# A change to a kernel

A Trainium2 kernel in Tile. Each change is traced through the code before it is run; then its result is given, and at the end why.

## The inputs

From the reference program:

~~~python
D_MODEL = 1024
BATCH = 1
SEQ = 256
DEPTH = 1
CTX_LEN = 256
GRID_W = 64
EPS = 1e-6
ATT_HEADS = 8
ATT_KV_HEADS = 2
ATT_GROUP = ATT_HEADS // ATT_KV_HEADS
HEAD_DIM = 128
ROPE_PAIRS_PER_AXIS = HEAD_DIM // 4
ROPE_THETA = 10000.0
Q_BLOCK = 128
GLA_HEADS = 4
GLA_DK = 64
GLA_DV = 128
GLA_RANK = 16
GLA_TAU = 16.0
GLA_CHUNK = 64
HY_WIDTH = 512
HY_ORDER = 2
HY_BANDS = 16
HY_EMB = 1 + 2 * HY_BANDS
HY_FFN = 64
HY_DECAY_SLOW = -math.log(1e-2) / 1.5
HY_DECAY_FAST = -math.log(1e-2) / 0.3
N_EXPERTS = 16
N_GROUPS = 4
EXPERTS_PER_GROUP = N_EXPERTS // N_GROUPS
TOP_K = 2
D_EXPERT = 512
N_BRANCH = 3
ATT_Q_W = ATT_HEADS * HEAD_DIM
ATT_KV_W = ATT_KV_HEADS * HEAD_DIM
GLA_K_W = GLA_HEADS * GLA_DK
GLA_V_W = GLA_HEADS * GLA_DV
KV_SPLITS = (ATT_KV_W, ATT_KV_W, GLA_K_W, GLA_V_W, 2 * GLA_RANK)
REST_SPLITS = (ATT_Q_W, GLA_K_W, GLA_V_W, 3 * HY_WIDTH, N_BRANCH * D_MODEL)
N_KV_COLS = sum(KV_SPLITS)
N_IN = N_KV_COLS + sum(REST_SPLITS)
DEPTH_2 = 2
PLE_DIM = 256
def setup_inputs(seed=0):
    out = dict(first_inputs(seed))
    for name, value in second_inputs(seed + 1).items():
        if name != "x":
            out[name + "_2"] = value
    return out
def setup_inputs(seed=0):
    import zlib
    import numpy as np
    out = dict(_drawn_inputs(seed))
    spreads = {}
    factors = {'q_norm_g': 8.0,
     'k_norm_g': 8.0,
     'gla_ba': 8.0,
     'gla_norm_g': 5.134,
     'hy_conv_b': 4.454,
     'hy_pos_b1': 8.0,
     'hy_sin_freq': 8.0,
     'hy_pos_b2': 5.719,
     'hy_decay': 2.85,
     'ab_q_norm_2': 8.0,
     'ab_kv_norm_2': 8.0,
     'c_subln_2': 8.0,
     'ffn_conv_b_2': 8.0}
    for name, (base, spread) in spreads.items():
        noise = np.random.default_rng([zlib.crc32(name.encode()), seed]).standard_normal(out[name].shape)
        drawn = base * np.exp(spread * noise) if base else spread * noise
        out[name] = jnp.asarray(drawn.astype(out[name].dtype))
    for name, factor in factors.items():
        out[name] = (out[name] * factor).astype(out[name].dtype)
    return out
~~~

## The kernel

This version passes the check below. Parts that the changes do not touch are left out, as marked.

~~~python
import math
from contextlib import ExitStack
import numpy as np
import concourse.bass as bass
import concourse.tile as tile
from concourse import mybir
F32 = mybir.dt.float32
F32R = mybir.dt.float32r
I32 = mybir.dt.int32
AF = mybir.ActivationFunctionType
OP = mybir.AluOpType
AX = mybir.AxisListType.X
PSUM = bass.MemoryType.PSUM
N = 256
D = 1024
CAP = 64
N_EXP = 16
# ... lines 18 to 20 left out
CGROUPS = {
    "base": "ident ones up ones16 slots tri invf_a invf_b",
    "pick": "pick",
    "gla": "incl_f incl_b suf_f suf_b low ind",
# ... lines 25 to 30 left out
def shape_constants():
# ... lines 32 to 34 left out
    same = (s // 64) == (t // 64)
# ... lines 36 to 42 left out
    one["low"] = s > t
# ... lines 44 to 47 left out
    for k in ("incl_f", "incl_b", "suf_f", "suf_b", "low", "up", "ind"):
        one[k] = one[k] * sixteenth
    one["ones16"] = np.ones((128, 128)) / 16
    one["slots"] = np.tile(np.arange(64)[None, :] / 16 + 1, (128, 1))
# ... lines 52 to 89 left out
    cols, groups, at, n = {}, {}, [], 0
    for g, names in CGROUPS.items():
        start = n
        for k in names.split():
            v = np.asarray(one[k], dtype=f32)
            cols[k] = (g, slice(n - start, n - start + v.shape[1]))
            at.append(v)
            n += v.shape[1]
        groups[g] = slice(start, n)
# ... lines 99 to 101 left out
def pack(w, kt, cols):
    k, m = w.shape
# ... lines 104 to 107 left out
def lay_out(I):
# ... lines 109 to 114 left out
    ak = w_in[:, 0:256].reshape(D, 2, 128)[:, :, eo].reshape(D, 256)
    aq = w_in[:, 1312:2336].reshape(D, 8, 128)[:, :, eo].reshape(D, 1024)
# ... lines 117 to 129 left out
    out["moe_gu"] = np.concatenate([pack(np.concatenate([wg[e], wu[e]], 1), 2, 1024) for e in range(N_EXP)], 0)
    down = np.concatenate([pack(wd[e], 2, 1024) for e in range(N_EXP)], 0)
# ... lines 132 to 141 left out
    out["c_qk"] = pack(cw[:, :2048].reshape(D, 2, 4, 256).transpose(0, 2, 1, 3).reshape(D, 2048), 4, 512)
# ... lines 143 to 163 left out
    out["par"] = np.ascontiguousarray(np.concatenate([par[k] for k, _ in PAR], 1))
# ... lines 165 to 189 left out
def offsets(spec):
    out, n = {}, 0
    for k, w in spec:
        out[k] = slice(n, n + w)
# ... lines 194 to 198 left out
def stream_order():
    o = []
    def add(name, lo, hi, kt, cols, cut="k"):
        for i in range(lo, hi):
            o.append((name, i, kt, cols, cut))
# ... lines 204 to 232 left out
    for e in range(N_EXP):
        add("moe_gu", 4 * e, 4 * e + 4, 2, 1024, None)
        if e > 1 and e % 2 == 0 or e == N_EXP - 1:
# ... lines 236 to 257 left out
            if j in range(1, 9):
                add(f"ffn_down{i}", j - 1, j, 2, 1024)
        add(f"ffn_down{i}", 8, 11, 2, 1024)
        add(f"ple_gate{i}", 0, 4, 4, 512)
    return o
# ... lines 263 to 269 stand in the diff
AHEAD = {None: 3, "last": 5}
MOD2_BRG = {(b, j) for b in range(3) for j in range(4) if (b, j) < (2, 2)}
MOD2_BR = {(b, j) for b in range(2) for j in range(2 if b else 4)}
NEAR = 4
WHOLE = {1, 3}
class Clocked:
# ... lines 276 to 279 left out
    def __getattr__(self, name):
# ... lines 281 to 283 left out
        def call(*args, **kw):
            aps = [x for x in (*args, *kw.values()) if hasattr(x, "tensor") and hasattr(x, "shape")]
            k = self.kind
            n = math.prod(aps[0].shape[1:])
# ... lines 288 to 290 left out
            else:
                if "in_" in kw or len(aps) > 1:
                    n = max(n, math.prod(aps[1].shape[1:]))
# ... lines 294 to 311 left out
    def add(self, gen, beside=None):
        self.jobs.append([gen, max(Clocked.now["S"], Clocked.now["V"]) + 0.15, beside])
        return gen
# ... lines 315 to 333 left out
def program(ctx, tc, A, out, dump=None):
# ... lines 335 to 337 left out
    sb = ctx.enter_context(tc.tile_pool(name="sb", bufs=1))
    pp = ctx.enter_context(tc.tile_pool(name="pp", bufs=8, space=PSUM))
    V, S, G, P = nc.vector, nc.scalar, nc.gpsimd, nc.tensor
    V, S, P = Clocked(V, "V"), Clocked(S, "S"), Clocked(P, "P")
    Clocked.now.update(P=0.0, S=0.0, V=0.0)
    Clocked.there.clear()
    uid = [0]
    def T(shape, name, dt=F32, tag=None):
        n = 4
        for s in shape[1:]:
            n *= s
        if tag is None:
            for t, lim in (("us", 128), ("uh", 512), ("u1", 1024), ("u2", 2048), ("u4", 4096), ("u8", 8192)):
                if n <= lim:
                    tag = t
                    break
        uid[0] += 1
        t = sb.tile(list(shape), dt, tag=tag, bufs=BUFS.get(tag, 1), name=f"{name}{uid[0]}")
        return t
    def T2(shape, name):
        n = 4 * math.prod(shape[1:])
        if n > 4096:
            return T(shape, name + "H", F32R), T(shape, name + "L", F32R)
        t = T([shape[0], 2, *shape[1:]], name, F32R)
        return t[:, 0], t[:, 1]
    def PS(name="ps"):
        uid[0] += 1
        t = pp.tile([128, 512], F32, tag="ps", bufs=8, name=f"{name}{uid[0]}")
        return t
    def mm3(ps, aH, aL, bH, bL, start, stop):
        P.matmul(ps, aH, bH, start=start, stop=False)
        P.matmul(ps, aH, bL, start=False, stop=False)
        P.matmul(ps, aL, bH, start=False, stop=stop)
    def split(h, l, src):
        S.activation(h, src, AF.Copy)
        V.tensor_tensor(l, src, h, op=OP.subtract)
    def bcast(ap, cols):
        return bass.AP(tensor=ap.tensor, offset=ap.offset, ap=[[0, 128], [1, cols]])
    def rsqrt(v, n, tag="us"):
        y = T([128, n], "rs", tag=tag)
        a = T([128, n], "rsa", tag=tag)
        V.tensor_scalar(y.bitcast(I32), v.bitcast(I32), -0.5, 1597463007.0, op0=OP.mult, op1=OP.add)
        for _ in range(3):
# ... lines 381 to 384 left out
    def rsqrt1(v, eps, n=1, between=()):
        w, y, a = (T([128, 1], "rs") for _ in range(3))
# ... lines 387 to 389 left out
        for _ in range(3):
            if between:
                between.pop(0)()
# ... lines 393 to 396 left out
    pieces = [(i, u) for i, o in enumerate(order) for u in range(PIECES.get(o[4], 1))]
    raws, halves = {}, {}
    pos = {"raw": 0, "split": 0, "take": 0}
    def load(depth=None):
        at = order[pieces[min(pos["take"], len(pieces) - 1)][0]]
        at = "last" if at[0][:8] == "ffn_down" and at[1] >= LAST else at[0]
        while pos["raw"] < len(order):
            i = pos["raw"]
            name, b, kt, cols, _ = order[i]
            if len(raws) >= (depth or (RAW_MOE + 2 if at[:3] == name[:3] == "moe" else RAW.get(at, RAW[None]))):
                break
            if len(raws) >= RAW_MOE + 2:
                raws[i] = [T([128, cols], "raw", tag="u4") for _ in range(kt)]
                for k, t in enumerate(raws[i]):
                    nc.sync.dma_start(t, A[name][b][:, k * cols:k * cols + cols])
            else:
                t = T([128, kt, cols], "raw", tag="u8")
                nc.sync.dma_start(t.rearrange("p k c -> p (k c)"), A[name][b])
                raws[i] = t if name[:3] != "moe" else [t[:, k] for k in range(kt)]
            pos["raw"] += 1
# ... lines 417 to 422 left out
    def stream(depth=0):
        load()
        here = pieces[min(pos["take"], len(pieces) - 1)][0]
        depth = depth or ahead_of(*order[here][:2])
        while order[here][0] not in ("mod1", "moe_gu", "moe_down") and pos["split"] < len(pieces) and len(halves) <= depth:
# ... lines 428 to 431 left out
            if cut is not None:
# ... lines 433 to 440 left out
                halves[i, u] = T2(list(w.shape), "w")
                split(*halves[i, u], w)
                if u == n - 1:
                    raws.pop(i)
                    load()
            pos["split"] += 1
    def take(name, b, u=0):
# ... lines 448 to 451 left out
        return halves.pop((i, u)) if order[i][4] is not None else raws.pop(i)
    side = Side()
    def lin_tok(name, first, nk, xs, mts, cols, evac, sub=None, cut=2, hold=0, ready=None):
        ps = {m: PS() for m in mts}
        at, n, kept = 0, nk * cut, []
        def go(m, w, at, last):
            c = sub.get(m, cols) if sub else cols
            kt = w[0].shape[1]
# ... lines 460 to 464 left out
            side.tick()
        for i in range(n):
            if i == 0 and ready:
                ready(mts[0])
            w = take(name, first + i // cut, i % cut)
# ... lines 470 to 473 left out
            at += w[0].shape[1]
# ... lines 475 to 481 left out
    def lin_two(name, xs, evac, ready):
        ps = {(n, m): PS() for n in range(2) for m in range(2)}
        for part in ((0, 1, 2, 3, 4, 5), (6, 7)):
            kept = []
            for m in range(2):
                for j, i in enumerate(part):
# ... lines 488 to 499 left out
    def lin_feat(wh, wl, j, x, ps):
        kt = wh.shape[1]
        c = slice(j * 128, j * 128 + 128)
# ... lines 503 to 505 left out
    def feat_block(name, b, x, per=1):
        for u in range(2):
            wh, wl = take(name, b, u)
            for j in range(per):
# ... lines 510 to 513 left out
                side.tick()
# ... lines 515 to 517 left out
    def load_consts(g, eng):
        sp = CSPAN[g]
        t = T([128, sp.stop - sp.start], "c_" + g, tag={"base": "c_base", "win": "u4"}.get(g))
        eng.dma_start(t, A["cdata"][:, sp])
# ... lines 522 to 527 left out
    def load_x(name):
        xc.append(T([128, 2, D], name))
# ... lines 530 to 532 left out
    fl = {k: T(shape, k, tag=tag) for k, shape, tag in (
# ... lines 534 to 538 left out
    load_consts("pick", G)
    load_consts("base", nc.sync)
    G.memset(fl["decay"], 0.0)
    G.dma_start(fl["decay"][0:128:32], A["decay"].rearrange("o (q c) -> (o q) c", q=4))
    S.dma_start(fl["skip"], A["skip"])
    rows = {}
    def load_row(name, eng=S):
        cols, n = ROWS[name]
        t = T([128, n], name)
        eng.dma_start(t, bcast(A[name], n))
# ... lines 549 to 551 left out
    load(4)
# ... lines 553 to 561 left out
    def sin_of(dst, src, n, parts):
        k = T([parts, n], "sk")
        r = src
        magic = 12582912.0
        V.tensor_scalar(k, src, 1 / (2 * math.pi), magic, op0=OP.mult, op1=OP.add)
        V.tensor_scalar(k, k, magic, None, op0=OP.subtract)
# ... lines 568 to 572 left out
    def hy_filters():
# ... lines 574 to 578 left out
        dH, dL = T2([128, 512], "dr")
        S.activation(dH, drow, AF.Copy)
        for i, w in enumerate((w1, w2)):
# ... lines 582 to 590 left out
            if i == 0:
                V.tensor_tensor(dL, drow, dH, op=OP.subtract)
# ... lines 593 to 598 left out
        ex = [T([128, 2048], "ex") for _ in range(2)]
# ... lines 600 to 604 left out
        for m in range(2):
# ... lines 606 to 611 left out
            if m == 0:
                G.memset(f[0:1, :, 1, :], 0.0)
# ... lines 614 to 616 left out
            V.tensor_tensor(O_[m], f[:, :, 0], f[:, :, 1], op=OP.subtract)
# ... lines 618 to 628 left out
        sp = st["spec"] = [T([128, 2, 2, 512], "spec") for _ in range(2)]
        def spectrum(w, src, base):
            for o in range(2):
                for ft in range(2):
                    ps = PS()
                    for m in range(2):
                        P.matmul(ps, fwd[:, m, base + ft * 128:base + ft * 128 + 128], src[m][:, o], start=m == 0, stop=m == 1)
# ... lines 636 to 641 left out
        ps = PS()
# ... lines 643 to 664 left out
    hyf = side.add(hy_filters())
# ... lines 666 to 671 left out
    def normed(i):
        src, ss = xc[i], T([128, 2], "ss")
        for m in range(2):
            j = T([128, D], "junk")
            S.activation(j, src[:, m], AF.Square, accum_out=ss[:, m:m + 1])
# ... lines 677 to 682 left out
    def turned(i):
        t = T([128, 8, 256], "xnT")
        for k2 in range(4):
# ... lines 686 to 707 left out
        for _ in range(STEPS1[k]):
# ... lines 709 to 725 left out
        for k2 in range(0, 10, 2):
# ... lines 727 to 734 left out
    for k2, _ in enumerate(modulated(0)):
        stream(k2 + 0.5)
        for _ in range(STEPS2[k2]):
# ... lines 738 to 761 left out
    def attention():
# ... lines 763 to 786 left out
        for m in range(2):
            src = aq[:, m].rearrange("p (h d) -> p h d", h=8)
# ... lines 789 to 808 left out
        for m in range(4):
            src = kv[:, m, :256].rearrange("p (h d) -> p h d", h=2)
# ... lines 811 to 825 left out
        banks, probs, pts = {}, {}, {}
# ... lines 827 to 847 left out
        def turn(h):
            pt = pts[h] = T([128, 4, 2, 128], "pT")
            for m in range(2):
                ps = PS()
                e, _ = probs.pop((h, m))
# ... lines 853 to 895 left out
    ps = PS()
# ... lines 897 to 900 left out
    def gla():
# ... lines 902 to 913 left out
        for i2 in (1, 0):
# ... lines 915 to 921 left out
            for i, (ps, t) in enumerate(zs):
                S.activation(t, t, AF.Ln, bias=1.0)
                V.scalar_tensor_tensor(las[:, i2, i], ps, 0.0, t, op0=OP.min, op1=OP.subtract)
# ... lines 925 to 929 left out
        for i in range(2):
            ps = PS()
            P.matmul(ps[:, :256], C("low"), cla[:, i, :256], start=True, stop=i == 1)
# ... lines 933 to 939 left out
            V.tensor_tensor(e, e, cgk[:, i].unsqueeze(1).to_broadcast([128, 2, 256]), op=OP.mult)
        ps = PS()
        for i in range(2):
            for dp in range(4):
                c = (i * 4 + dp) * 2
                P.matmul(ps[:, c:c + 2], la[:, i, dp * 128:dp * 128 + 128], C("ind"), start=True, stop=True)
# ... lines 946 to 949 left out
        for d in range(2):
            Sf = states[d] = T([128, 2, 256], "S")
            ps = PS()
            for p in range(2):
                for i in range(2):
                    c = slice(d * 256 + p * 128, d * 256 + p * 128 + 128)
                    v = slice(p * 256, p * 256 + 256)
# ... lines 957 to 962 left out
        first = [True, True]
        def add_o(h, rows, i, p, lhs, rhs, stop):
            P.matmul(po[h][rows, (2 * i + p) * 128:(2 * i + p) * 128 + 128], lhs, rhs, start=first[h], stop=stop)
            first[h] = False
        def direction(d):
            w = "fb"[d]
            for i in ((0, 1), (1, 0))[d]:
                cols = slice(d * 256, d * 256 + 256)
# ... lines 971 to 990 left out
                def added(r):
                    ps = PS()
                    q = slice(r * 64, r * 64 + 64)
                    for p in range(2):
                        v = slice(p * 256, p * 256 + 256)
# ... lines 996 to 1000 left out
                for p in range(2):
                    for h in range(2):
                        q = slice(h * 64, h * 64 + 64)
                        P.matmul(pa2[h][:, p * 128:p * 128 + 128], kT[q, p], qT[q, p], start=True, stop=True)
                for h in range(2):
                    V.copy_predicated(attb[:, d, h:4:2], mk[:, d].unsqueeze(1).to_broadcast([128, 2, 128]),
                                      pa2[h][:, :256].rearrange("p (h t) -> p h t", h=2))
                adds = added(order[0])
                for n, r in enumerate(order):
# ... lines 1010 to 1017 left out
                    if n == 0:
                        for p in range(2):
                            for h in range(2):
                                add_o(h, slice(0, 128), i, p, attb[:, d, 2 * p + h], gv[:, i, p * 256 + h * 128:p * 256 + h * 128 + 128], False)
                    t = slice(r * 64, r * 64 + 64)
                    for p in range(2):
                        for h in range(2):
                            q = slice(h * 64, h * 64 + 64)
# ... lines 1026 to 1034 left out
        V.tensor_tensor(gog.rearrange("p m (h d) -> p (m h) d", d=128), gog.rearrange("p m (h d) -> p (m h) d", d=128),
                        gain.unsqueeze(1).to_broadcast([128, 8, 128]), op=OP.mult)
        yH, yL = T2([128, 4, 256], "yg")
        st["ygla"] = (yH, yL)
        ys = []
        for h in range(2):
# ... lines 1041 to 1048 left out
            V.tensor_tensor(y, o3, r.unsqueeze(2).to_broadcast([128, 4, 128]), op=OP.mult)
# ... lines 1050 to 1053 left out
        for h2 in range(2):
            ps = PS()
            for a in range(2):
                for i in range(2):
                    P.transpose(ps[:, a * 256 + i * 128:a * 256 + i * 128 + 128], ys[a][:, 2 * i + h2], ident)
            split(yH[:, 2 * h2:2 * h2 + 2], yL[:, 2 * h2:2 * h2 + 2], ps.rearrange("p (a t) -> p a t", a=2))
# ... lines 1060 to 1066 left out
    def hyena_cols():
# ... lines 1068 to 1070 left out
        for b in range(6):
# ... lines 1072 to 1079 left out
            side.tick()
        st["uc"] = uc
    def hyena():
# ... lines 1083 to 1087 left out
        fH, fL = T2([128, 2, 512], "fwd")
        split(fH, fL, C("fwd").rearrange("p (m f) -> p m f", m=2))
        invH, invL = T2([128, 4, 256], "inv")
        split(invH, invL, C("inv").rearrange("p (k t) -> p k t", k=4))
        zH, zL = T2([128, 2, 512], "z")
# ... lines 1093 to 1103 left out
        for o in range(2):
            YH, YL = T2([128, 4, 512], "Y")
            sp = st["spec"][o]
            sC, sD = sp[:, 0], sp[:, 1]
            for ft in range(2):
                pr, pi = PS(), PS()
                for ps, b in ((pr, 0), (pi, 256)):
                    for m in range(2):
                        c = slice(b + ft * 128, b + ft * 128 + 128)
# ... lines 1113 to 1116 left out
                V.tensor_tensor(a, a, b, op=OP.subtract)
# ... lines 1118 to 1126 left out
            if o == 0:
                zH, zL = T2([128, 2, 512], "z")
                for m in range(2):
                    ps = PS()
                    for k in range(4):
                        c = slice(m * 128, m * 128 + 128)
# ... lines 1133 to 1137 left out
            else:
                yH, yL = T2([128, 4, 256], "yh")
                st["yhy"] = (yH, yL)
                for c2 in range(2):
                    ps = PS()
                    for a in range(2):
                        c = slice((2 * c2 + a) * 128, (2 * c2 + a) * 128 + 128)
# ... lines 1145 to 1151 left out
    side.finish(hyf)
    hyj = hyena()
    glj = side.add(glj)
    hyj = side.add(hyj)
    acc2, mod2, spreads = {}, [], []
    def mod_block(i):
# ... lines 1158 to 1169 left out
        if k == 7:
            bm = st["bm"]
            V.tensor_tensor(bm, acc2.pop(hf), bm, op=OP.add)
            spreads.append(mod_spread(st.pop("bm")))
# ... lines 1174 to 1176 left out
    def turned_half(src, k4):
        pt = PS()
        for k in range(4):
            P.transpose(pt[:, k * 128:k * 128 + 128], src[:, (4 * k4 + k) * 128:(4 * k4 + k) * 128 + 128], ident)
# ... lines 1181 to 1186 left out
    def mod_spread(rows):
        rH, rL = T2([128, 512], "mrow")
        split(rH, rL, rows)
        yield
        for a in range(2):
            t = T([128, D], "mod2")
            for n in range(2):
                ps = PS()
                q = slice(32 * (2 * a + n), 32 * (2 * a + n) + 32)
# ... lines 1196 to 1200 left out
        if len(mod2) == 2:
            ts = [turned_half(mod2[1], k4) for k4 in range(2)]
# ... lines 1203 to 1209 left out
    for b, br in ((2, "att"), (1, "gla"), (0, "hy")):
        g = T([128, 8, 256], "gate")
        for j in range(4):
# ... lines 1213 to 1217 left out
            side.tick()
# ... lines 1219 to 1223 left out
        side.finish({"att": att, "gla": glj, "hy": hyj}[br])
        y = st["y" + br]
        ys = y.__getitem__ if br == "att" else by_k(y)
        if br == "hy":
            xt = T([128, 2, D], "x")
            G.dma_start(xt, A["x"].rearrange("(m p) d -> p m d", p=128))
            mH, mL = T2([128, 8, 256], "m")
        per = 2 if br == "att" else 4
        for i in range(8 // per):
            for j, ps in enumerate(feat_block("w_br_" + br, i, ys, per // 2)):
                c = slice(per * i + 2 * j, per * i + 2 * j + 2)
# ... lines 1235 to 1240 left out
            side.tick()
# ... lines 1242 to 1247 left out
    def lin_sq(name, xs, evac, before=(), quarters=(0, 1, 2, 3), whole=None):
        ps = {(m, n): PS() for m in range(2) for n in range(2)}
        kept = []
        def go(m, n, q, w):
            for k in range(2):
                first, last = q == quarters[0] and k == 0, q == quarters[3] and k == 1
                if whole and q in WHOLE:
                    P.matmul(ps[m, n], whole(2 * q + k, m), w[:, k, n * 512:n * 512 + 512], start=first, stop=last)
                else:
                    h, l = xs(2 * q + k, m)
                    mm3(ps[m, n], h, l, w[0][:, k], w[1][:, k], first, last)
            side.tick()
        for i, q in enumerate(quarters):
            if q in before:
                before[q]()
            if i == 2 and "prepare" in st:
                st.pop("prepare")()
# ... lines 1265 to 1280 left out
    load_row("row_r", G)
    posi = T([128, 2], "posi", I32)
    G.dma_start(posi, A["pos"])
    lp = T([128, 256], "lamv")
    G.dma_start(lp, bcast(A["lam"], 256))
    g2n = T([128, D], "g2n")
    G.dma_start(g2n, bcast(A["norm2_g"], D))
    rb = T([128, N_EXP], "rb")
    V.tensor_scalar(rb, Rc("router_b"), 0.5, None, op0=OP.add)
    def spread():
        for _ in spreads[1]:
# ... lines 1292 to 1298 stand in the diff
            turned.extend(turned_half(h2s[0][0], k4) for k4 in range(2))
        c = slice(n * 512, n * 512 + 512)
        if n == 0:
            h2s[m] = T([128, D], "h2"), T([128, 2], "ss2")
        h, ss = h2s[m]
        V.tensor_tensor(x1[:, m, c], ps, gate1[:, c], op=OP.mult)
        V.tensor_tensor(x1[:, m, c], x1[:, m, c], xt[:, m, c], op=OP.add)
        j = T([128, 512], "junk2")
# ... lines 1307 to 1313 stand in the diff
            return
# ... lines 1315 to 1332 stand in the diff
        pa[m][n] = PS("pa")
        P.matmul(pa[m][n], ident, x1[:, m, n * 512:n * 512 + 512], start=True, stop=False)
    psr = PS()
    lin_sq("w_out", xs_of((mH, mL)), ev_out, {3: spread}, whole=lambda k, m: msum[:, k, m * 128:m * 128 + 128])
    engines = [mybir.EngineType.PE, mybir.EngineType.DVE, mybir.EngineType.Activation, mybir.EngineType.SP]
    tc.mark_branch_hint_location("full", "LikelyTaken", engines=engines)
    for k4 in range(2):
        turned.append(turned_half(h2s[1][0], k4))
# ... lines 1341 to 1353 stand in the diff
    def R(shape, name):
        return T(shape, name, tag="us")
    sg = R(E3, "scores")
    for m in range(2):
# ... lines 1358 to 1366 stand in the diff
        n = v.shape[1]
        shape = [128, n, 4, 4]
        a, b = T(shape, "ge"), T(shape, "gt")
        other, own = v.unsqueeze(2).to_broadcast(shape), v.unsqueeze(3).to_broadcast(shape)
        V.tensor_tensor(a, other, own, op=OP.is_gt)
        V.tensor_tensor(b, other, own, op=OP.is_ge)
        V.copy_predicated(a, C("tri").bitcast(I32).rearrange("p (i j) -> p i j", i=4).unsqueeze(1).to_broadcast(shape), b)
        V.tensor_reduce(count, a, axis=AX, op=OP.add)
# ... lines 1375 to 1378 left out
    V.scalar_tensor_tensor(top, cnt, 1.5, s4, op0=OP.is_lt, op1=OP.mult)
    gs, cg2 = R([128, 8], "gs"), R([128, 8], "cg")
    V.tensor_reduce(gs, top, axis=AX, op=OP.add)
    ahead(gs.rearrange("p (m g) -> p m g", g=4), cg2.rearrange("p (m g) -> p m g", g=4))
    V.tensor_scalar(cnt, cnt, 1.5, None, op0=OP.is_lt)
# ... lines 1384 to 1390 stand in the diff
    P.matmul(ps[:, 16:32], C("ones16"), mask[:, 0], start=False, stop=False)
    P.matmul(ps[:, 32:48], C("ones16"), mask[:, 0], start=False, stop=False)
    P.matmul(ps[:, 32:48], C("ones16"), mask[:, 1], start=False, stop=True)
    residual(3)
    load(RAW_MOE + 2 + 1)
    most = R([128, 1], "most")
    V.tensor_reduce(most, ps[:, 32:48], axis=AX, op=OP.max)
    most_i = T([128, 1], "mosti", I32, tag="us")
    V.tensor_scalar(most_i, most, 16.0, None, op0=OP.mult)
# ... lines 1400 to 1432 stand in the diff
        for a in range(2):
            for m in range(2):
                P.matmul(ps[a * 64:a * 64 + 64, 256:257], d[:, m, a * 64:a * 64 + 64], kept[:, m, 2 * g + a:2 * g + a + 1], start=m == 0, stop=m == 1)
# ... lines 1436 to 1443 stand in the diff
        g, den = R(E3, "gates"), R([128, 2], "den")
        V.tensor_scalar(g, sg, 0.5, 0.5, op0=OP.mult, op1=OP.add)
        V.tensor_tensor(g, mask, g, op=OP.mult)
        V.tensor_reduce(den, g, axis=AX, op=OP.add)
        V.reciprocal(den, den)
        V.tensor_tensor(g, g, den.unsqueeze(2).to_broadcast(E3), op=OP.mult)
        return g
    full = nc.values_load(most_i[0:1, 0:1], min_val=0, max_val=N)
    with tc.If(full > CAP, label="full"):
        gates = weights()
        fT = [h2s[m] for m in range(2)]
        fw = [T([128, 512], "full") for _ in range(2)]
        gu = {(q, m): PS("full") for q in range(2) for m in range(2)}
        hfs, hts = (lambda t: (t[:, 0], t[:, 1]))(T([128, 2, 512], "full")), [T([128, 512], "full") for _ in range(2)]
        turn = [0]
        for m in range(2):
            for k4 in range(2):
                for k in range(4):
                    P.transpose(gu[k4, m][:, k * 128:k * 128 + 128], h2s[m][:, (4 * k4 + k) * 128:(4 * k4 + k) * 128 + 128], ident)
                S.activation(fT[m][:, 512 * k4:512 * k4 + 512], gu[k4, m], AF.Copy)
        for e in range(N_EXP):
            def fetch(k, i, q):
# ... lines 1466 to 1468 left out
                if k == "down" and b % 2 and e > N_EXP - 3:
                    b, c = 2 * (N_EXP - 2 + q) + 1, e % 2 * 2 + i % 2
# ... lines 1471 to 1494 left out
    next(first)
    next(first)
# ... lines 1497 to 1499 left out
    V.tensor_scalar(kept, kept, keep, None, op0=OP.mult)
    gated, hids, done = {}, {}, {}
    low, high = slice(0, 64), slice(64, 128)
    def load_p(i):
        st["pt"] = pt = T([128, 2, 256], "pt", tag="u4")
        S.dma_start(pt, A[f"p{i}"].rearrange("(k p) t -> p k t", p=128))
    def split_p():
        hl = T2([128, 2, 256], "p")
        split(*hl, st.pop("pt"))
        st["p"] = hl
# ... lines 1510 to 1516 stand in the diff
            t = T([128, 512], "gu")
            S.activation(t, ps, AF.Copy)
            gated[e] = t
    def hidden(e):
        t = gated.pop(e)
        ps = PS()
        for f in range(4):
            P.transpose(ps[:, f * 128:f * 128 + 128], t[:, f * 128:f * 128 + 128], ident)
        p4 = ps.rearrange("p (f w s) -> p f w s", f=4, w=2)
        if e % 2 == 0:
            hids[e // 2] = T([128, 2, 4, 64], "hid")
        hid = hids[e // 2][:, e % 2]
# ... lines 1529 to 1535 stand in the diff
        done[g] = back, []
        for i in range(2):
            if not (last and i):
                ws = [take("moe_down", 4 * g + 2 * a + i) for a in range(2)]
            for k, n in ((k, n) for n in range(2) for k in range(2)) if last and i else ((k, n) for k in range(2) for n in range(2)):
                if last and i and not k:
                    wn = take("moe_down", 4 * g + 1 + 2 * n)
                for a, q in enumerate((low, high)):
                    w = wn[a][:, k * 512:k * 512 + 512] if last and i else ws[a][k][:, n * 512:n * 512 + 512]
                    P.matmul(ps[n][q], hid[:, a, 2 * i + k], w, start=i + k == 0, stop=i + k == 2)
                if i and k:
                    y = T([128, 512], "y")
                    V.scalar_tensor_tensor(y, ps[n], gsl, gate2[:, n * 512:n * 512 + 512], op0=OP.mult, op1=OP.mult)
                    if not last:
                        hl = T2([128, 512], "y")
                        split(*hl, y)
                    done[g][1].append(y if last else hl)
    def combine(g):
        back, ys = done.pop(g)
        for n in range(2):
            for m in range(2):
                b = back[:, m * 128:m * 128 + 128]
                if g == N_EXP // 2 - 1:
# ... lines 1559 to 1565 left out
    for w, n in (("a", 8), ("b", 16)):
# ... lines 1567 to 1573 left out
        V.tensor_scalar(k, k, magic, None, op0=OP.subtract)
# ... lines 1575 to 1588 left out
    V.tensor_tensor(pr, lp[:, :, 0], lp[:, :, 1], op=OP.mult)
    l2 = T([128, 2], "lam2")
    V.tensor_reduce(l2, pr, axis=AX, op=OP.add)
    S.activation(l2, l2, AF.Exp)
    V.scalar_tensor_tensor(lam, l2[:, 1:2], -LAMBDA_INIT, l2[:, 0:1], op0=OP.add, op1=OP.subtract)
# ... lines 1594 to 1613 stand in the diff
    load_row("row_b")
    load_consts("win", S)
    load_p(0)
    hidden(N_EXP - 1)
    down(N_EXP // 2 - 1)
    stream(1)
    combine(N_EXP // 2 - 1)
    x = T([128, 2, D], "x2")
    def sum_x(m):
        for n in range(2):
            c = slice(n * 512, n * 512 + 512)
# ... lines 1625 to 1628 left out
    def feat_tile(hl, src, m, nk):
        c = slice(m * 128, m * 128 + 128)
        for k4 in range(0, nk, 4):
            w = min(4, nk - k4)
            ps = PS()
            for a in range(w):
                P.transpose(ps[:, a * 128:a * 128 + 128], src[:, m, (k4 + a) * 128:(k4 + a) * 128 + 128], ident)
            v = ps[:, :w * 128].rearrange("p (a t) -> p a t", a=w)
            if len(hl) == 2:
                split(hl[0][:, k4:k4 + w, c], hl[1][:, k4:k4 + w, c], v)
            else:
                S.activation(hl[0][:, k4:k4 + w, c], v, AF.Copy)
    def to_feat(src, nk, to=None):
        hl = [to] if to is not None else T2([128, nk, 256], "x")
        for m in range(2):
            feat_tile(hl, src, m, nk)
        return hl
    def rope2(v, w, m, nh):
        c2, s2 = rot[w]
        n = c2.shape[3]
        t = T([128, nh, 2, n], "rp", tag="u1")
        v4 = v.rearrange("p h (t n) -> p h t n", t=2)
        for a in range(2):
            V.tensor_tensor(t[:, :, a], v4[:, :, 1 - a], s2[:, m, a].unsqueeze(1).to_broadcast([128, nh, n]), op=OP.mult)
        V.tensor_tensor(v, v, c2[:, m].rearrange("p t n -> p (t n)").unsqueeze(1).to_broadcast([128, nh, 2 * n]), op=OP.mult)
        V.tensor_tensor(v4, v4, t, op=OP.add)
    def soft(ps, scale, e, nb, sm):
        p2 = ps.rearrange("p (m t) -> p m t", m=2)
        V.tensor_reduce(nb, p2, axis=AX, op=OP.max)
# ... lines 1658 to 1660 left out
    def diagonal(r):
        n = r.shape[1]
# ... lines 1663 to 1667 left out
    def score_pair(get, p, add=None):
        banks = [PS(), PS()]
        for m in range(2):
            c = slice(m * 128, m * 128 + 128)
            for a in range(2):
                ps, qk = banks[a][:, m * 256:m * 256 + 256], get(2 * p + a)
# ... lines 1674 to 1677 left out
        for ps in banks:
            if add:
                add(ps)
        return banks
    def turn_head(t, e, d=None):
        ps = PS()
# ... lines 1684 to 1691 left out
    def pair_attention(get, scale, add, v, y, base, ready=lambda: True):
        probs, pts = {}, {}
        yH, yL = y
        def weigh(p):
            ps, pt = PS(), pts.pop(p)
            for k in range(2):
                for a in range(2):
                    c = slice(p * 128 + a * 64, p * 128 + a * 64 + 64)
                    P.matmul(ps[a * 64:a * 64 + 64, :256], v[:, k, c], pt[:, a, k], start=k == 0, stop=k == 1)
            split(yH[:, base + p], yL[:, base + p], ps[:, :256])
        for p in range(6):
            while p > 1 and not ready():
                yield 0.5
            if 0 < p < 5:
                pts[p - 1] = T([128, 2, 2, 256], "pp")
                for a in range(2):
                    turn_head(pts[p - 1][:, a], *probs.pop(2 * p - 2 + a))
            if p < 4:
                banks = score_pair(get, p, add)
            if p < 4:
                new = []
                for ps in banks:
# ... lines 1714 to 1718 left out
            if p < 4:
                yield
                for a, (e, sm) in enumerate(new):
                    probs[2 * p + a] = e, diagonal(sm)
            yield
    def ple_proj(i, p):
        o = T([128, 2, D], "pq")
        ws = [take(f"ple_proj{i}", 0, k) for k in range(2)]
        for m in range(2):
            for n in range(2):
                ps = PS("pq")
                for k in range(2):
                    h, l = xs_of(p)(k, m)
                    c = slice(n * 512, n * 512 + 512)
# ... lines 1733 to 1735 left out
    def mixer_ab(x, evac):
# ... lines 1737 to 1741 left out
        xf = T2([128, 8, 256], "x")
# ... lines 1743 to 1763 left out
        for m in range(2):
            rope2(lat[:, m, 640:].unsqueeze(1), "b", m, 1)
# ... lines 1766 to 1774 left out
        def attention_a():
            f = T([128, 2, 4, 256], "qkT")
            counts.extend((T([128, 128], "idr", F32R), T2([128, 512], "lnc")))
# ... lines 1778 to 1784 left out
            def get(h):
                q = slice((h % 2) * 64, (h % 2) * 64 + 64)
                return [f[q, n, h // 2] for n in range(2)]
            yield from pair_attention(get, 0.125, add_counts, va, y, 0, lambda: 2 in there)
        y = T2([128, 8, 256], "ab")
# ... lines 1790 to 1797 left out
        ps = {(m, n): PS() for m in range(2) for n in range(2)}
        for u in range(2):
            wh, wl = take("ab_kv", 0, u)
            for m in range(2):
# ... lines 1802 to 1804 left out
                side.tick()
        for m in range(2):
# ... lines 1807 to 1810 left out
            V.tensor_copy(kb[:, m, :, 64:], lat[:, m, 640:].unsqueeze(1).to_broadcast([128, 8, 32]))
            rope2(qb[:, m].rearrange("p (h d) -> p h d", h=8)[:, :, 64:], "b", m, 8)
        def attention_b():
            bT = {}
            def turned(p):
                bT[p] = T([96, 2, 2, 256], "bT", tag="u8")
                for w, t in enumerate((qb.rearrange("p m (h d) -> p m h d", h=8), kb)):
# ... lines 1818 to 1824 left out
            turned(0)
            yield
            for p, _ in enumerate(pair_attention(get, 96 ** -0.5, None, vb.rearrange("p m h d -> p m (h d)"), y, 4)):
                if p % 2 == 0 and p < 6:
                    turned(p // 2 + 1)
                    bT.pop(p // 2 - 1, None)
                yield
        jb = side.add(attention_b())
        ja = side.add(attention_a(), jb)
# ... lines 1834 to 1836 left out
        lin_sq("ab_out", xs_of(y), evac, {0: lambda: side.finish(ja), 2: lambda: side.finish(jb)}, (2, 3, 0, 1))
        dump("abH", y[0])
    def mixer_c(x, evac):
        xf = T2([128, 8, 256], "x")
        xs = xs_of(xf)
        yH, yL = T2([128, 8, 256], "yc")
        there = {}
        def attention(n, src):
            def get(j):
                h, q = j // 2, slice((j % 2) * 64, (j % 2) * 64 + 64)
                return qk[0][q, h], qk[1][q, h], qk[0][q, 2 + h], qk[1][q, 2 + h]
            qk = to_feat(src, 4)
            yield
            nb, sm = (lambda t: (t[:, 0], t[:, 1]))(T([128, 2, 2, 2, 2], "sm"))
            banks = [ps for h in range(2) for ps in score_pair(get, h)]
            es = (lambda t: (t[:, 0], t[:, 1]))(T([128, 2, 2, 2, 256], "pe"))
            for j, ps in enumerate(banks):
# ... lines 1854 to 1858 left out
            for h, e in enumerate(es):
# ... lines 1860 to 1865 left out
            for h, e in enumerate(es):
# ... lines 1867 to 1870 left out
            ps, vc = PS("oc"), there.pop(n)
            for h in range(2):
                for m in range(2):
                    c = slice((2 * m + h) * 128, (2 * m + h) * 128 + 128)
# ... lines 1875 to 1884 left out
            V.tensor_tensor(o, o, r.unsqueeze(2).to_broadcast([128, 4, 128]), op=OP.mult)
# ... lines 1886 to 1890 left out
            k, p2 = slice(2 * n, 2 * n + 2), ps.rearrange("p (a t) -> p a t", a=2)
            S.activation(yH[:, k], p2, AF.Copy, scale=sg)
            V.scalar_tensor_tensor(yL[:, k], p2, sg, yH[:, k], op0=OP.mult, op1=OP.subtract)
# ... lines 1894 to 1896 left out
        for w, n in C_ORDER:
# ... lines 1898 to 1909 left out
            if n > 1:
                side.finish(jobs[n - 2])
            jobs.append(side.add(attention(n, qk), jobs[-1] if jobs else None))
        split_p()
        lin_sq("c_out", xs_of((yH, yL)), evac, {q: lambda q=q: side.finish(jobs[q]) for q in range(4)})
        dump("ycH", yH)
    def layer(x, kind, i, run):
        v = T([128, 2, D], "v")
        halves = (slice(0, 512), slice(512, 1024))
        def prepare():
            st["gb"] = gb = T([128, 2, D], "gb")
            nc.sync.dma_start(gb.rearrange("p a d -> p (a d)"), bcast(A[f"{kind}_gb{i}"], 2 * D))
        def evac(m, n, ps):
# ... lines 1923 to 1933 left out
            def centred(c):
                V.scalar_tensor_tensor(v[:, m, c], v[:, m, c], mv[:, 0:1], gb[:, 0, c], op0=OP.subtract, op1=OP.mult)
# ... lines 1936 to 1939 left out
        def feats(m):
            if not m:
                f.extend(T2([128, 8, 256], "x"))
            feat_tile(f, v, m, 8)
        st["prepare"] = prepare
        st["first"] = lambda: feats(0)
        run(evac)
        if "first" in st:
            st.pop("first")()
        return v, f, feats
    def ffn(i, xf, evac):
        pd = [[PS("pd") for _ in range(2)] for _ in range(2)]
# ... lines 1952 to 1954 left out
        def down(j, m, k, ns=(0, 1)):
# ... lines 1956 to 1959 left out
            c = slice(m * 128, m * 128 + 128)
            for n in ns:
                v = slice(n * 512, n * 512 + 512)
                mm3(pd[m][n], hH[:, k, c], hL[:, k, c], wh[:, 0, v], wl[:, 0, v], j == 0 and k == 0, j == 10 and k == 1)
            if m and 1 in ns:
                ws.pop((j, k))
        for j in range(11):
            if j == 9:
                st.pop("prepare")()
# ... lines 1969 to 1977 left out
            hid[j] = T2([128, 2, 256], "fh")
# ... lines 1979 to 1988 left out
        for n in range(2):
            for j, k in last:
                down(j, 1, k, (n,))
            if n:
                st.pop("first")()
            evac(1, n, pd[1][n])
    for i in range(2):
        x, xf, feats = layer(x, "ln_mix", i, lambda evac: (mixer_c if i else mixer_ab)(x, evac))
        pq = ple_proj(i, st.pop("p"))
# ... lines 1998 to 2000 left out
        def evac(m, n, ps):
            c = slice(n * 512, n * 512 + 512)
# ... lines 2003 to 2014 left out
def build(nc, arrays, dump_outs=None):
    A = {k: nc.dram_tensor("in_" + k, a.shape, mybir.dt.from_np(a.dtype), kind="ExternalInput").ap() for k, a in arrays.items()}
    out = nc.dram_tensor("out_0_dram", (1, N, D), F32, kind="ExternalOutput").ap()
# ... lines 2018 to 2027 left out
~~~

## The check

Each version is built for the chip and then run in the instruction-level simulator with its race detector on. The run must end, and the outputs must be finite and agree with the reference within bounds. A version can fail by a data race, a semaphore race, a deadlock, NaN or inf, wrong values, a read of memory that it has not written, or a refusal by the build. The simulator fills memory that was never written with NaN and refuses most reads of bytes that still belong to an earlier tile. Tile gives a tile its slot at its first write; tiles of one tag take their slots in the order in which the code first writes them, while other ready work may be reordered; a deadlock over slots is found when the kernel is built. The race detector takes semaphore waits and drains, with what follows from them, as order. Queue order serves between TensorE's matmuls and transposes, except in the row-tile case below; on another engine it does not order a compute instruction's write after an earlier compute instruction's read, whatever the distance. It also counts as data races, when nothing orders them, two engines on one PSUM bank and 32-partition quadrant, reads included; two matmuls from different row tiles of one tiling mode into one bank and quadrant; and two Pool instructions in which different Q7 cores both read or both write the same 16 partitions, the cores being counted from each operand's start partition. A wait on an engine's compute instruction covers its earlier compute instructions. Most reads of SBUF or PSUM bytes last written under another tensor's name are refused, padding included.

## Change 1, to the kernel above

~~~diff
--- before.py
+++ after.py
@@ -263,7 +263,7 @@
 BUFS = {"u8": 19, "u4": 8, "u2": 6, "u1": 4, "uh": 4, "us": 7}
 LAST = 8
 RAW = {None: 3, "last": 2, "mod1": 8, "moe_gu": 9, "moe_down": 9}
-RAW_MOE = 15
+RAW_MOE = 17
 STEPS2 = (1, 1, 1, 0)
 STEPS1 = (1, 2, 2, 0, 0, 1, 0, 2)
 PIECES = {"k": 2, "c": 2, "3": 3, "": 1}
@@ -1292,7 +1292,7 @@
             pass
         V.scalar_tensor_tensor(mod2[2], mod2[2], 1.0, g2n, op0=OP.add, op1=OP.mult)
     x1 = T([128, 2, D], "x1")
-    h2s, rs, h2, turned = {}, {}, [], []
+    h2s, rs, turned = {}, {}, []
     def ev_out(m, n, ps):
         gate1, shift2, scale2, _ = mod2
         if m and not n:
@@ -1307,7 +1307,7 @@
         S.activation(j, x1[:, m, c], AF.Square, accum_out=ss[:, n:n + 1])
         V.tensor_tensor(h[:, c], x1[:, m, c], scale2[:, c], op=OP.mult)
         if m and n:
-            load(RAW_MOE)
+            load(RAW_MOE - 2)
         if not n:
             if m:
                 normed2(0)
@@ -1315,18 +1315,11 @@
         V.tensor_tensor(ss[:, 0:1], ss[:, 0:1], ss[:, 1:2], op=OP.add)
         rs[m] = rsqrt1(ss[:, 0:1], 1e-6, D)
     def normed2(m, ns=(0, 1)):
-        if not m:
-            h2.extend(T2([128, 2, D], "h2"))
         h = h2s[m][0] if 0 in ns else h2s[m]
         h2s[m] = h
         for n in ns:
             c = slice(n * 512, n * 512 + 512)
             V.scalar_tensor_tensor(h[:, c], h[:, c], rs[m], mod2[1][:, c], op0=OP.mult, op1=OP.add)
-    def high(m):
-        S.activation(h2[0][:, m], h2s[m], AF.Copy)
-    def low(m, n, eng=V):
-        c = slice(n * 512, n * 512 + 512)
-        eng.tensor_tensor(h2[1][:, m, c], h2s[m][:, c], h2[0][:, m, c], op=OP.subtract)
     pa = [{}, {}]
     def residual(i):
         m, n = divmod(i, 2)
@@ -1341,13 +1334,10 @@
         if not k4:
             logits(turned, psr[:, 0:16], True, False)
             residual(0)
-    high(0)
     logits(turned[2:], psr[:, 16:32], False, True)
     normed2(1, (0,))
     for i in range(1, 3):
         residual(i)
-    low(0, 0)
-    h2H, h2L = h2
     gate2 = mod2[3]
     dump("x1", x1)
     E3 = [128, 2, N_EXP]
@@ -1358,9 +1348,6 @@
         V.scalar_tensor_tensor(sg[:, m], psr[:, m * 16:m * 16 + 16], rs[m], st["shifted"], op0=OP.mult, op1=OP.add)
     S.activation(sg, sg, AF.Tanh, scale=0.5)
     normed2(1, (1,))
-    high(1)
-    for n in range(2):
-        low(1, n, G)
     sel = R(E3, "sel")
     V.scalar_tensor_tensor(sel, sg, 0.5, rb.unsqueeze(1).to_broadcast(E3), op0=OP.mult, op1=OP.add)
     def ahead(v, count):
@@ -1384,7 +1371,6 @@
     mask = R(E3, "mask")
     V.scalar_tensor_tensor(mask.rearrange("p m (g e) -> p (m g) e", e=4), cg2.unsqueeze(2).to_broadcast([128, 8, 4]), 0.5, cnt,
                            op0=OP.is_lt, op1=OP.mult)
-    low(0, 1)
     ps = PS()
     mf = mask.rearrange("p m e -> p (m e)")
     P.matmul(ps[:, 0:32], C("up"), mf, start=True, stop=False)
@@ -1400,33 +1386,27 @@
     rank = R(E3, "rank")
     V.scalar_tensor_tensor(rank.rearrange("p m e -> p (m e)"), ps[:, :32], 1.0, mf, op0=OP.add, op1=OP.mult)
     grouped = {}
-    def gather(q):
-        dp = dps[q] = T([128, 2, 4, 64], "dp", F32R)
-        shape = [128, 2, 4, 64]
-        V.tensor_tensor(dp, rank[:, :, 4 * q:4 * q + 4].unsqueeze(3).to_broadcast(shape),
+    def gather(g):
+        dp = T([128, 2, 2, 64], "dp")
+        shape = [128, 2, 2, 64]
+        V.tensor_tensor(dp, rank[:, :, 2 * g:2 * g + 2].unsqueeze(3).to_broadcast(shape),
                         C("slots").unsqueeze(1).unsqueeze(1).to_broadcast(shape), op=OP.is_equal)
+        d = dp.rearrange("p m a s -> p m (a s)")
         yield
-        xg = xgs[q] = [T([128, 4, 4, 64], "xg") for _ in range(2)]
+        xg = T([128, 8, 2, 64], "xg")
+        grouped[g] = xg,
         for k4 in range(2):
-            banks = [PS(), PS()]
-            for w, src in enumerate((h2H, h2L)):
-                for k2, ps in enumerate(banks):
-                    for m in range(2):
-                        for k in range(2):
-                            c = slice((k4 * 4 + 2 * k2 + k) * 128, (k4 * 4 + 2 * k2 + k) * 128 + 128)
-                            P.matmul(ps[:, k * 256:k * 256 + 256], src[:, m, c], dp[:, m].rearrange("p a s -> p (a s)"),
-                                     start=w + m + k == 0, stop=w + m + k == 3)
-                if w == 0 and q:
-                    yield
-            for k2, ps in enumerate(banks):
-                p4 = ps.rearrange("p (k a s) -> p k a s", k=2, a=4)
-                if k2:
-                    V.tensor_copy(xg[k4][:, 2:4], p4)
-                else:
-                    S.activation(xg[k4][:, 0:2], p4, AF.Copy)
+            ps = PS()
+            for m in range(2):
+                for k in range(4):
+                    c = slice((k4 * 4 + k) * 128, (k4 * 4 + k) * 128 + 128)
+                    P.matmul(ps[:, k * 128:k * 128 + 128], h2s[m][:, c], d[:, m], start=m + k == 0, stop=m + k == 4)
+            p4 = ps.rearrange("p (k a s) -> p k a s", k=4, a=2)
+            if k4:
+                V.tensor_copy(xg[:, 4:], p4)
+            else:
+                S.activation(xg[:, :4], p4, AF.Copy)
             yield
-    def way(g):
-        d = dps[g // 2][:, :, g % 2 * 2:g % 2 * 2 + 2].rearrange("p m a s -> p m (a s)").bitcast(F32)
         ps = PS()
         for m in range(2):
             P.transpose(ps[:, m * 128:m * 128 + 128], d[:, m], ident)
@@ -1436,8 +1416,7 @@
         back, gsl = T([128, 256], "back", F32R), T([128, 1], "gsl")
         S.activation(back, ps[:, :256], AF.Copy)
         V.tensor_copy(gsl, ps[:, 256:257])
-        grouped[g] = (back, gsl)
-    xgs, dps = {}, {}
+        grouped[g] = (xg, back, gsl)
     first = gather(0)
     next(first)
     def weights():
@@ -1510,7 +1489,7 @@
     def gate_up(e, i, ps):
         w = take("moe_gu", 4 * e + i)
         for k in range(2):
-            x = xgs[e // 4][i // 2][:, (2 * i + k) % 4, e % 4]
+            x = grouped[e // 2][0][:, 2 * i + k, e % 2]
             for a, q in enumerate((low, high)):
                 P.matmul(ps[q], x, w[k][:, a * 512:a * 512 + 512], start=i + k == 0, stop=i + k == 4)
         if i == 3:
@@ -1529,7 +1508,7 @@
         S.activation(hid, p4[:, :, 0], AF.Silu)
         V.tensor_tensor(hid, hid, p4[:, :, 1], op=OP.mult)
     def down(g):
-        back, gsl = grouped.pop(g)
+        _, back, gsl = grouped.pop(g)
         hid = hids.pop(g)
         ps = [PS(), PS()]
         last = g == N_EXP // 2 - 1
@@ -1594,20 +1573,21 @@
     V.tensor_scalar(sg, Pc("subln"), 1.0 - LAMBDA_INIT, None, op0=OP.mult)
     for e in range(N_EXP):
         g = e // 2
-        if e % 4 == 1 and e + 3 < N_EXP:
-            nxt = side.add(gather(e // 4 + 1))
+        if e % 2 == 0 and e + 2 < N_EXP:
+            nxt = side.add(gather(g + 1))
         ps = PS()
         for i in range(4):
             gate_up(e, i, ps)
             if i == 1 and e:
                 hidden(e - 1)
-            if i == 0 and e % 2:
-                way(g)
+            if e == 0 and i == 1:
+                for _ in first:
+                    pass
             if i == 2 and e % 2 and g:
                 combine(g - 1)
             if i != 1:
                 side.tick()
-        if e % 4 == 3 and e + 1 < N_EXP:
+        if e % 2 and e + 1 < N_EXP:
             side.finish(nxt)
         if e % 2 == 0 and g:
             down(g - 1)
~~~

### Trace

1. The hunks, in order.
 - `RAW_MOE` 15 → 17: raw-weight depth over tags u8 and u4.
 - `h2` list dropped, and `load(RAW_MOE)` becomes `load(RAW_MOE - 2)`.
 - `normed2` no longer makes the F32R pair `h2` (two u8 tiles). `high` and `low` are deleted, with all their calls and `h2H, h2L`.
 - `gather` goes per pair of experts: `dp` is [128,2,2,64] F32, `xg` is [128,8,2,64], one PSUM bank per `k4`, and `way` is folded in.
 - `grouped[g]` becomes a triple; `xgs` and `dps` go.
 - `gate_up` and `down` are re-indexed.
 - The expert loop adds a gather at each even `e` up to 12, drains `first` at e=0, i=1, and finishes `nxt` at odd `e` up to 13.

2. Raw depth. `load(RAW_MOE - 2)` is 15, as before. `load(RAW_MOE + 2 + 1)` is now 20: raws 0 to 18 go to u8 (8192 bytes, 19 slots) and raw 19 takes the branch `len(raws) >= RAW_MOE + 2`, two u4 tiles. Does u8 have room? The old peak was 17 raws plus `h2H` and `h2L`, also 19. `x1` is last read by `residual(3)`, just before the load. Raws are taken in load order, so a delayed DMA waits only for an earlier release. Non-moe names under a moe head are still capped by `RAW["moe_gu"]` = 9. This closes.

3. Removed names. `h2H`, `h2L`, `high(m)` and `low(m, n)` have no surviving printed use; the later `low, high = slice(0, 64), slice(64, 128)` is independent. `h2s[m]` becomes the plain tile at `h2s[m] = h`: for m=0 through `normed2(0)`, for m=1 through `normed2(1, (0,))`. `normed2(1, (1,))` fills the second half. Both precede the gathers, and Tile orders the cross-engine reads.

4. Gather arithmetic. `start=m + k == 0` holds only at m=0, k=0. The Trainium skill's PSUM page says such a matmul clears the bits of the whole bank on the written quadrants; matmuls without it overwrite where clear and add where set. So m=0, k=1..3 overwrite their 128-column parts and m=1 adds. Could `m + k == 4` come early? With k ≤ 3 the sum is 4 only at m=1, k=3, the final matmul. The output is 4 × 128 = 512 fp32, one bank.
 Operands `h2s[m][:, c]` and `d[:, m]` are both F32 in SBUF, 128 by 128. The stationary slice has tokens on partitions, so the result is feature by slot. `p4` is [128,4,2,64], matching `xg[:, :4]` and `xg[:, 4:]`.

5. Indices. The old index took feature block 2i+k from two tiles. The new `grouped[e // 2][0][:, 2 * i + k, e % 2]` takes blocks 0..7 from one tile. For e=5 it is group 2, member 1; `rank[:, :, 4:6]` member 1 is expert 5. `kept[:, m, 2 * g + a]` matches the same a. The slice is [128,64] contiguous F32, like the weights.

6. Generator timing. Yields are: after `dp`, after k4=0, after k4=1. The early `next(first)` and the two after the If reach the third yield, so both halves of `xg` are issued before e=0. `for _ in first` then does the way part, after `kept` was scaled by `keep`. `gather(1)`, added at e=0, is finished at the end of e=1, before `gate_up(2, 0, ps)`; `gather(7)` is added at e=12 and finished at e=13. `down(0)` runs at the end of e=2 and finds a triple; `down(7)` does too. Could `down(g - 1)` pop a group still used by `gate_up`? At e=2g the last use, e=2g-1, has been issued. This closes.

7. The full branch overwrites `h2s` through `fT = [h2s[m] ...]`. Previously the gather read separate tiles. When that branch runs, the gather would read transposed values. `V.tensor_scalar(kept, kept, keep, None, op0=OP.mult)` scales the weights carried by `gsl`; the definition of `keep` is left out, but it reads as the existing switch that makes the packed path contribute nothing when full. The overwritten values are finite and the slot comparison does not read them, so a zero `gsl` still gives zero.

8. Slots of u1 (4). `dp` is 2·2·64·4 = 1024 bytes, moved from u2 to u1; `back` is 1024 bytes too. At e=2g+1 before i=2: `back` of g-1, g and g+1, and `dp` of g+1, at most four. A further u1 holder would delay `back` of g+1 at most until the last read of `dp` of g+1, which does not depend on it. `lp` is read by the lambda lines before the loop. No cycle.

9. Slots of us (7). `gsl` may now exist for two groups, beside `rank`, `kept` and `lam`, which is five on the printed names. No cycle appears.

10. Slots of u4 (8), the tight one. `h2s` (2) now live until `gather(7)`; `gate2` is 1; `xg` current and next are 2; the raw pair is 2; the split `y` of `T2([128, 512], "y")` is 4096 bytes, 2 per group. At `down(0)` after e=2 the sum is 9 if `xg` of group 2 is already written. By the consumption order raw 19 is `gate_up(3, 3)` (12 gate tiles, 4 down tiles, then e=3). So the second `y` waits for `gate_up(3, 3)` or for the release of the first `y`, while `combine(0)`, written earlier at e=3, i=2, waits for that second `y` in its n=1 part. Is this a cycle on TensorE? It would be only if all of `combine(0)` waited for the second `y`. `gate_up(3, 3)` needs its raw pair, `xg` of group 1 and an already open bank; none depends on `combine(0)`. The n=0 matmuls of `combine(0)` read only `ys[0]`, the first `y`. So they run, free the first `y`, and the second `y` proceeds. The old code had the same sum: four `xg`, `gate2`, the pair and two `y` made 9.
 After e=3 the sum is 7. `win` and `pt` come after the loop, when `h2s` are free.

11. PSUM. Gather now needs one bank instead of two. With four `pa` banks, one gate bank, one way bank and two for `down`, the total is 8; `hidden` releases its bank before `down`. Banks are taken in written order and each release depends on earlier work. Every reader of a bank is ordered by Tile.

12. Weighing. Values, indices, lifetimes of names and u8 space all close. The riskiest new access is the long-lived `h2s` in u4 together with the raw pair at `down(0)`. It closes because the n=0 matmuls of `combine(0)` need only the first `y` and free its slot for the second. Left-out lines could still hold another u4 tile, which leaves some risk of a slot deadlock. The forecast is a pass, with deadlock as the main alternative.

Verdict before the run: it passes the check (chance of passing: 75 in 100).

### Result

The version passed the check. It also gave the right result on a Trainium2 chip.

## Why change 1 passed

A near version deadlocked:

~~~text
DeadlockException: Deadlock detected!
Tile xg718_5941 (needed by I-5951, InstActivation from kernel.py::307) is waiting for a slot of tag 'u4' of pool 'sb' (bufs=8); all of that tag's slots are held by h2621_4033, h2632_4083, mod2618_4021, raw676_4229, raw677_4230, raw678_4233, raw679_4234, xg695_5832.
Tile ps727_5989 (needed by I-5990, InstMatmult from kernel.py::307) is waiting for a slot of tag 'ps' of pool 'pp' (bufs=8); all of that tag's slots are held by pa654_4164, pa657_4182, pa658_4184, pa671_4219, ps719_5942, ps720_5952, ps722_5959, ps724_5975.
[cut]
~~~

From that version to this one:

~~~diff
--- before.py
+++ after.py
@@ -1379,5 +1379,5 @@
     P.matmul(ps[:, 32:48], C("ones16"), mask[:, 1], start=False, stop=True)
     residual(3)
-    load(RAW_MOE + 2 + 2)
+    load(RAW_MOE + 2 + 1)
     most = R([128, 1], "most")
     V.tensor_reduce(most, ps[:, 32:48], axis=AX, op=OP.max)
~~~

The tightest place is tag `u4`, 8 slots of 4096 bytes. With `RAW_MOE = 17`, `load(RAW_MOE + 2 + 1)` allows 20 raws: 19 in `u8`, one as a pair of `u4` tiles. When `gather(1)` first writes its `xg`, the printed holders are two `h2`, one `mod2` (`gate2`), two raws and the first `xg`: 6 of 8, so the new `xg` gets a slot.

The near version's `load(RAW_MOE + 2 + 2)` allows 21, hence two pairs. Its message lists exactly `h2621`, `h2632`, `mod2618`, `raw676` to `raw679` and `xg695`: 8 of 8. `xg718` waits.

Waiting for the pairs is no help: they are consumed at `gate_up(3, 3)` and `gate_up(4, 0)`, which follow. Only `xg695` could go early, after expert 1's `gate_up`. But PSUM is full too: four `pa` banks live to the last combine, and `ps719`, `ps720`, `ps722`, `ps724` hold the rest while `ps727` waits. Likely `ps719` is a gather bank whose `S.activation(xg[:, :4], p4, AF.Copy)` (I-5951) needs `xg718`, so the expert-1 work that would free `xg695` is stuck behind it. The message is cut and does not name that link.

The deciding rule, that a slot is given at first write and a cycle is refused at build, comes from the stated Tile behaviour and the message.

The trace in hindsight. The forecast was right. Step 10 decided it: `u4` is the tight tag, and the raw pair is among its holders. Recounted, its 9 at `down(0)` (2 `h2s`, 1 `gate2`, 2 `xg`, 2 raws, 2 `y`) and the 7 after e=3 stand. 

Step 10 did not count the earlier moment at `gather(1)`, where 6 of 8 are held, and step 11 counted banks without linking a gather bank's release to an `xg` slot; the near version fails at that link. Steps 7, 8 and 9 rest partly on left-out lines (`keep`, other holders of `u1` and `us`). The pass settles the slot doubts of steps 8 to 10 and the final worry about a further `u4` tile; the message shows no other `u4` holder at that moment.

To carry over. When a change deepens prefetch into a tag shared with working tiles, count that tag's holders at each first write, starting with the first new working tile. Also check whether the PSUM banks waiting to be copied into that tile block the work that would free a slot.
